# A change to a kernel

A Trainium2 kernel in raw Bass. Each change is traced through the code before it is run; then its result is given, and at the end why.

## The inputs

From the reference program:

~~~python
D_MODEL = 1024
BATCH = 1
SEQ = 1024
DEPTH = 2
QBLOCK = 128
WINDOW = 128
EPS = 1e-6
ROPE_THETA = 10000.0
MLA_HEADS = D_MODEL // 128
MLA_Q_RANK = D_MODEL // 4
MLA_KV_RANK = D_MODEL // 8
MLA_NOPE = 64
MLA_ROPE = 32
MLA_V = 64
SWA_HEADS = D_MODEL // 128
SWA_KV_HEADS = SWA_HEADS // 4
SWA_HEAD_DIM = 64
FOX_HEADS = D_MODEL // 64
FOX_HEAD_DIM = 64
FOX_WIDTH = FOX_HEADS * FOX_HEAD_DIM
FORGET_BIAS_INIT = 2.0
EVEN_WIDTH = MLA_HEADS * MLA_V + SWA_HEADS * SWA_HEAD_DIM
EVEN_SPLITS = (MLA_Q_RANK, MLA_KV_RANK, MLA_ROPE, SWA_HEADS * SWA_HEAD_DIM,
               SWA_KV_HEADS * SWA_HEAD_DIM, SWA_KV_HEADS * SWA_HEAD_DIM, EVEN_WIDTH)
ODD_SPLITS = (FOX_WIDTH, FOX_WIDTH, FOX_WIDTH, FOX_HEADS, FOX_WIDTH)
N_EVEN = (DEPTH + 1) // 2
N_ODD = DEPTH // 2
DEPTH_2 = 1
MIX_WIDTH = D_MODEL
MLSTM_WIDTH = D_MODEL // 2
MLSTM_HEADS = 4
MLSTM_HEAD_DIM = MLSTM_WIDTH // MLSTM_HEADS
CHUNK = 64
CONV_WIDTH = 4
POOL_WIDTH = MIX_WIDTH - MLSTM_WIDTH
MEM_LEN = 256
def setup_inputs(seed=0):
    out = dict(first_inputs(seed))
    for name, value in second_inputs(seed + 1).items():
        if name != "x":
            out[name + "_2"] = value
    return out
def setup_inputs(seed=0):
    import zlib
    import numpy as np
    out = dict(_drawn_inputs(seed))
    spreads = {}
    factors = {'e_g_in': 3.056,
     'e_g_q_a': 8.0,
     'e_g_kv_a': 8.0,
     'e_sinks': 36.514,
     'b_i_2': 64.0,
     'head_norm_g_2': 4.912,
     'router_bias_2': 2.912,
     'ln_moe_b_2': 2.853,
     'o_g_in': 8.0,
     'o_b_f': 5.364,
     'pool_scale_2': 3.677}
    for name, (base, spread) in spreads.items():
        noise = np.random.default_rng([zlib.crc32(name.encode()), seed]).standard_normal(out[name].shape)
        drawn = base * np.exp(spread * noise) if base else spread * noise
        out[name] = __import__('jax').numpy.asarray(drawn.astype(out[name].dtype))
    for name, factor in factors.items():
        out[name] = (out[name] * factor).astype(out[name].dtype)
    return out
~~~

## The kernel

This version passes the check below. Parts that the changes do not touch are left out, as marked.

~~~python
from contextlib import ExitStack
import concourse.bass as bass
from concourse import mybir
F32 = mybir.dt.float32
BF16 = mybir.dt.bfloat16
I32 = mybir.dt.int32
U32 = mybir.dt.uint32
ALU = mybir.AluOpType
ACT = mybir.ActivationFunctionType
AXX = mybir.AxisListType.X
MUL, ADD, SUB, MAX, MIN = ALU.mult, ALU.add, ALU.subtract, ALU.max, ALU.min
S = 1024
# ... lines 13 to 44 left out
KW = 256
class Event:
    def __init__(self, sem, base=0):
        self.sem, self.base, self.n = sem, base, 0
# ... lines 49 to 62 left out
    def wait_ge(self, event, value):
        if value > self.seen.get(id(event), 0):
            self.eng.wait_ge(event.sem, event.base + value)
            self.seen[id(event)] = value
class Chain:
    def __init__(self, eng, sem):
        self.eng, self.sem, self.n = eng, sem, 0
# ... lines 70 to 72 left out
    def done(self):
        self.eng.wait_ge(self.sem, self.n)
def program(nc, x, xt, positions, e_g_in, e_w_in, e_g_q_a, e_w_q_up, e_g_kv_a, e_w_kv_up, e_sinks, e_w_out,
# ... lines 76 to 80 left out
    with ctx:
# ... lines 82 to 84 left out
        A = ctx.enter_context(nc.sbuf_tensor("arena", [128, 52920], F32))
# ... lines 86 to 109 left out
        XB = [area(4 * KW) for _ in range(3)]
# ... lines 111 to 168 left out
        V = Waits(vec)
        C = Waits(act)
        P = Waits(pe)
        G = Waits(pool)
# ... lines 173 to 175 left out
        gs = Chain(pool, event("pool_step").sem)
        sq_done, eps_done, pow_done = event("squares_summed"), event("variance"), event("root")
        xn_done, x_turned = event("tile_normed"), event("tile_turned")
# ... lines 179 to 228 left out
        for e in (sq_done, eps_done, pow_done):
# ... lines 230 to 233 left out
        def sp_entry():
# ... lines 235 to 238 left out
            load(XB[0], x[0][0:128, :], d_x[0])
            load(CST, cst[:, 0:C_N], d_c)
            load_xt(1)
            load(XB[1], x[0][128:256, :], d_x[1])
            load_xt(2)
            load(XB[2], x[0][256:384, :], d_x[2])
            load_xt(3)
            up = e_w_kv_up[0].rearrange("p (h a c) -> a p h c", h=8, a=2)
            for t in range(3, NT):
                Y.wait_ge(sq_done, t - 2)
                load(XB[t % 3], x[0][128 * t:128 * t + 128, :], d_x[t % 3])
# ... lines 250 to 317 left out
        def rope(dst, src, tmp, t, heads):
            co = cosT[:, t:t + 1, :].to_broadcast([128, heads, 32])
            s0 = sinT[:, t:t + 1, 0:16].to_broadcast([128, heads, 16])
            s1 = sinT[:, t:t + 1, 16:32].to_broadcast([128, heads, 16])
# ... lines 322 to 326 left out
        def pe_entry():
            for i in range(NT + 1):
# ... lines 329 to 340 left out
                if i >= 1:
# ... lines 342 to 351 left out
                    P.wait_ge(pow_done, t + 1)
                    tr(bank(4 + t // 4)[:, 128 * (t % 4):128 * (t % 4) + 128],
                       XS[t][:, 2:3].to_broadcast([128, 128])).then_inc(root_spread.sem, 1)
        def act_entry_squares(t):
            C.wait_ge(d_x[t % 3], 16 * (t // 3 + 1))
            C.wait_ge(sq_done, t - 1)
            act.activation(scr(48 + 4 * (t % 2), 1024), XB[t % 3], ACT.Square, scale=1.0 / 32.0,
# ... lines 359 to 389 left out
        def dve_entry():
# ... lines 391 to 406 left out
            for i in range(NT + 1):
                if i < NT:
# ... lines 409 to 411 left out
                    vec.scalar_tensor_tensor(s[:, 2:4], XS[t][:, 1:2].to_broadcast([128, 2]), EPS, s[:, 0:2], MUL,
                                             ADD).then_inc(lat_eps.sem, 1)
                    V.wait_ge(pow_done, t + 1)
# ... lines 415 to 432 left out
        def pool_entry():
            G.wait_ge(const_done, 1)
            for t in range(2):
                G.wait_ge(eps_done, t + 1)
                root(XS[t][:, 2:3], XS[t][:, 1:2]).then_inc(pow_done.sem, 1)
            for t in range(NT):
# ... lines 439 to 441 left out
                if t + 2 < NT:
                    G.wait_ge(eps_done, t + 3)
                    root(XS[t + 2][:, 2:3], XS[t + 2][:, 1:2]).then_inc(pow_done.sem, 1)
# ... lines 445 to 507 left out
        def dve_queries():
            meet(V, entry_over)
            for i in range(NT + 1):
                if i < NT:
# ... lines 512 to 514 left out
                    co = cosT[:, i:i + 1, :].to_broadcast([128, 8, 32])
                    s0 = sinT[:, i:i + 1, 0:16].to_broadcast([128, 8, 16])
                    s1 = sinT[:, i:i + 1, 16:32].to_broadcast([128, 8, 16])
# ... lines 518 to 641 left out
        def dve_pairs(st, largest, gate, gate_ready, filler):
            for s in range(st.n + 2):
                if s < st.n:
                    largest(s)
                if 1 <= s <= st.n:
# ... lines 647 to 654 left out
                    vec.tensor_tensor(tiled(st.GR[:, i % 4, :], 2), tiled(gate(p, t), 2),
                                      a8[:, 4:6].rearrange("p (h c) -> p h c", c=1).to_broadcast([128, 2, 64]),
# ... lines 657 to 672 left out
        GE = [XB[2][:, 0:256], XB[2][:, 256:512]]
# ... lines 674 to 679 left out
        GT = [tiled(XB[0], 8), tiled(XB[1], 8)]
# ... lines 681 to 685 left out
        mla = Pairs(4, 10, 8, lambda i, h: PM[(2 * i + h) % 3], mla_turned_weights,
                    tiled(XB[2][:, 512:1024], 4), w1[:, 2560:3072])
# ... lines 688 to 801 left out
        GRS = [tiled(scr(44, 512), 4), tiled(XB[2][:, 512:1024], 4)]
# ... lines 803 to 964 left out
        def dve_swa():
            meet(V, mla_over)
            for s in range(32 + 4):
# ... lines 968 to 991 left out
                if 2 <= s <= 33:
# ... lines 993 to 998 left out
                    vec.tensor_tensor(tiled(GRS[i // 4 % 2][:, i % 4, :], 2), tiled(GT[p % 2][:, t, :], 2),
                                      a8[:, 6:8].rearrange("p (h c) -> p h c", c=1).to_broadcast([128, 2, 64]),
# ... lines 1001 to 1025 left out
        class Step:
            def __init__(self, sq):
                self.eps, self.pow, self.xn = eps_done.block(NT), pow_done.block(NT), xn_done.block(NT)
# ... lines 1029 to 1031 left out
        def load_tile(src, t, st):
            d = d_x[t % 3]
            load(XB[t % 3], src[128 * t:128 * t + 128, :], d)
# ... lines 1035 to 1048 left out
        def act_out_squares(st, i, stored):
# ... lines 1050 to 1053 left out
            act.activation(XN[i % 2], XB[i % 3], ACT.Square, scale=1.0 / 32.0,
                           accum_out=ent[i % 3][:, 0:1]).then_inc(sq_done.sem, 1)
        def dve_out_sum(st, i, xb):
            buf = XB[i % 3]
# ... lines 1058 to 1060 left out
        def dve_out_norm(st, i, gains):
            s, buf = ent[i % 3], XB[i % 3]
# ... lines 1063 to 1065 left out
            V.wait_ge(pow_done, st.pow + i + 1)
            vec.scalar_tensor_tensor(XN[i % 2], buf, s[:, 2:3], GN_O, MUL, MUL).then_inc(xn_done.sem, 1)
        xn_half = event("last_tile_half_normed")
        left_by_pool, right_by_pool, right_by_dve = lat_root, lat_normed, lat_out
        class PairStep:
            def __init__(self, sq, w, right, left, temps, made=0):
                self.eps, self.pow, self.xn = eps_done.block(NT), pow_done.block(NT), xn_done.block(NT)
# ... lines 1073 to 1117 left out
        def pe_pair_turn(st, t):
            P.wait_ge(ht_a, st.a + t)
            P.wait_ge(ht_v, st.v + t)
            whole = (xn_done, st.xn + t + 1)
            halves = st.half is not None and t == NT - 1
            turn_tile(XN[t % 2], x_turned, ready=((xn_half, st.half + 1) if halves else whole, whole))
        def pe_out_pairs(st, names, before, more=None, ahead=None, late={}, begun=0, behind=None, turned=None):
# ... lines 1125 to 1163 left out
        def act_pairs_rms(st, before, stored, made=0, ahead=None):
# ... lines 1165 to 1178 left out
        def act_pair_scale(st, t, xb):
            x_landed(C, xb, t)
            act.activation(XB[t % 3], XB[t % 3], ACT.Copy, scale=ALPHA).then_inc(st.scaled.sem, 1)
        def act_pairs_ln(st, before, xb, ahead=None, between=None, behind=None):
# ... lines 1183 to 1207 left out
        def dve_pair(st, p, i):
            n = p - st.first
            a, b, zb = XB[2 * p % 3], XB[(2 * p + 1) % 3], st.bank(p, i)
# ... lines 1211 to 1232 left out
        def dve_pairs_rms(st, names, before, xb, gains, made=0):
# ... lines 1234 to 1257 left out
        def pool_left_pair(st, p):
# ... lines 1259 to 1265 left out
            else:
                gs(pool.tensor_tensor(e[0], a21, a22, ADD))
                gs.done()
            gs(pool.tensor_tensor(e[1], e[0], a11, SUB))
            gs(pool.tensor_tensor(a21, a11, a21, SUB))
            gs.done()
            pool.tensor_tensor(e[2], a12, e[1], SUB).then_inc(st.left.sem, 1)
        def pool_pairs(st, names, before, xb, root_of, last=None):
# ... lines 1274 to 1278 left out
            for p in range(st.first, 4):
                n = p - st.first
                a, b = XB[2 * p % 3], XB[(2 * p + 1) % 3]
# ... lines 1282 to 1308 left out
        def pool_rms_root(st, i):
            s = ent[i % 3]
            G.wait_ge(eps_done, st.eps + i + 1)
            root(s[:, 2:3], s[:, 1:2]).then_inc(pow_done.sem, 1)
        def pool_ln_root(st, i):
            s = lnst[i % 3]
            G.wait_ge(eps_done, st.eps + i + 1)
            root(s[:, 15:16], s[:, 14:15]).then_inc(pow_done.sem, 1)
# ... lines 1317 to 1336 left out
        out1_over = over(res_done, xn_done, ht_a, ht_v, x_turned) + out1.over
        def sp_out1():
# ... lines 1339 to 1342 left out
            for t in range(NT):
                Y.wait_ge(res_done, out1.res + t + 1)
                sync.dma_start(x1[128 * t:128 * t + 128, :], XB[t % 3]).then_inc(d_sx[t % 3].sem, 16)
                if t + 3 < NT:
                    Y.wait_ge(xn_done, out1.xn + t + 1)
# ... lines 1348 to 1366 left out
        NLK = tiled(XB[2][:, 0:128], 8)
        ONEF = XB[2][:, 128:192]
        MX = XB[2][:, 192:200]
# ... lines 1370 to 1498 left out
        def pe_fox_unit(unit, ks=range(8)):
# ... lines 1500 to 1576 left out
        def pool_left(n):
# ... lines 1578 to 1582 left out
            gs(pool.tensor_tensor(e[0], w[1][0], w[1][1], ADD))
            gs.done()
            gs(pool.tensor_tensor(e[1], e[0], w[0][0], SUB))
            gs(pool.tensor_tensor(w[1][0], w[0][0], w[1][0], SUB))
            gs.done()
# ... lines 1588 to 1650 left out
        def pe_fox_spread_largest(u):
            for h in range(2):
                P.wait_ge(m_known, 2 * u + h + 1)
                for j in range(4):
                    m = tr(bank(4 + h)[:, 128 * j:128 * j + 128], MX[:, 4 * h + j:4 * h + j + 1].to_broadcast([128, 128]))
# ... lines 1656 to 1811 left out
        def dve_fox_move(u, h):
            g = u % 2
            V.wait_ge(m_spread, 2 * u + h + 1)
            for b, n, lo in fox_chunks(u):
                w = sx(g, h, b, lo, n)
                vec.tensor_tensor(w, w, tiled(bank(4 + h)[:, lo:512], 1).to_broadcast([128, n, 512 - lo]),
# ... lines 1818 to 1834 left out
        def dve_fox():
# ... lines 1836 to 1843 left out
            lf, e, zz = LC[0:16, :], NLC[0:16, :], XB[2][0:16, :]
# ... lines 1845 to 1856 left out
            vec.tensor_scalar(XB[2][:, 0:128], bank(5)[:, 0:128], -1.0, None, MUL).then_inc(lc_out.sem, 1)
# ... lines 1858 to 1889 left out
        def pool_fox():
# ... lines 1891 to 1893 left out
            for u in range(FOX_STEPS):
# ... lines 1895 to 1897 left out
                for h in range(2):
                    for i, (b, n, lo) in enumerate(fox_chunks(u)):
# ... lines 1900 to 1902 left out
                        for c in range(b, b + n):
                            s, su = sx(g, h, c, lo)[:, 0, :], SU[h][:, lo:512]
                            if c == 0:
                                if g == 0:
                                    gs(pool.tensor_copy(su, s))
                                continue
                            if c > 1 or g == 0:
                                gs.done()
                            m = pool.tensor_tensor(su, sx(g, h, 0, 0)[:, 0, :] if g and c == 1 else su, s, ADD)
                            if c < 4 * g + 3:
                                gs(m)
# ... lines 1914 to 1923 left out
        out2_over = over(res_done, xn_done, ht_a, ht_v, x_turned) + out2.over
        def sp_out2():
# ... lines 1926 to 1928 left out
            for t in range(NT):
                Y.wait_ge(xn_done, out2.xn + t + 1)
# ... lines 1931 to 2200 left out
        def dve_mix_gates_1():
# ... lines 2202 to 2237 left out
            vs(vec.tensor_tensor(g3(32), tiled(dif, 8), mp3.to_broadcast([4, 8, 128]), ADD))
            so3 = SO[0:4, :].rearrange("p (t c) -> p t c", c=1)
            vs(vec.tensor_tensor(g3(96), g3(0), so3.to_broadcast([4, 8, 128]), ADD))
# ... lines 2241 to 2245 left out
        def dve_mix_states():
            V.wait_ge(gate_act, 2)
            so_b = tiled(SO[0:4, :], 1).to_broadcast([4, 4, 8])
# ... lines 2249 to 2486 left out
        lnst = [stats(18) for _ in range(3)]
# ... lines 2488 to 2495 left out
        def sp_out_ln(st, src, *dst, late=None):
            for t in range(NT):
                if t == NT - 1 and late is not None:
                    late()
                Y.wait_ge(xn_done, st.xn + t + 1)
# ... lines 2501 to 2504 left out
        def dve_layer_norm(st, t, gains, stored, per):
            s, buf, xn = lnst[t % 3], XB[t % 3], XN[t % 2]
# ... lines 2507 to 2511 left out
            V.wait_ge(pow_done, st.pow + t + 1)
            vs.done()
            if t == NT - 1:
                vec.scalar_tensor_tensor(xn[:, 0:512], xn[:, 0:512], s[:, 15:16], BN_L[:, 0:512], MUL,
                                         ADD).then_inc(xn_half.sem, 1)
                vec.scalar_tensor_tensor(xn[:, 512:1024], xn[:, 512:1024], s[:, 15:16], BN_L[:, 512:1024], MUL,
                                         ADD).then_inc(xn_done.sem, 1)
            else:
                vec.scalar_tensor_tensor(xn, xn, s[:, 15:16], BN_L, MUL, ADD).then_inc(xn_done.sem, 1)
        def dve_pairs_ln(st, names, before, gains, stored, per=16):
# ... lines 2522 to 2525 left out
            for p in range(4):
# ... lines 2527 to 2535 left out
                dve_layer_stats(lnst[2 * p % 3], XB[2 * p % 3])
# ... lines 2537 to 2540 left out
                dve_layer_stats(lnst[(2 * p + 1) % 3], XB[(2 * p + 1) % 3])
# ... lines 2542 to 2550 left out
        out3_over = over(res_done, xn_done, ht_a, ht_v, x_turned) + out3.over
# ... lines 2552 to 2640 left out
        def pool_cross():
# ... lines 2642 to 2650 left out
            for n in range(4):
# ... lines 2652 to 2655 left out
                gs(pool.tensor_tensor(e[0], a21, a22, ADD))
                gs.done()
                gs(pool.tensor_tensor(e[1], e[0], a11, SUB))
                gs(pool.tensor_tensor(a21, a11, a21, SUB))
                gs.done()
# ... lines 2661 to 2811 left out
        out4_over = over(res_done, xn_done, ht_a, ht_v, x_turned, r_done) + out4.over
# ... lines 2813 to 2932 left out
        def dve_route():
# ... lines 2934 to 2942 left out
            for n_, (lo, hi) in enumerate(((0, 112), (112, 128))):
# ... lines 2944 to 2948 left out
                vs(vec.tensor_tensor(v3(SEL_[:, lo:hi], 16), v3(SCO[:, lo:hi], 16),
                                     tiled(RBs, 1).to_broadcast([128, (hi - lo) // 16, 16]), ADD))
# ... lines 2951 to 2955 left out
            for i, at in ((0, 0), (1, 3), (2, 5)):
                n = 3 - i
                vs(vec.tensor_tensor(two[:, :, at:at + n], s4[:, :, i:i + 1].to_broadcast([128, 32, n]), s4[:, :, i + 1:4], ADD))
# ... lines 2959 to 2963 left out
            vs(vec.tensor_tensor(v3(EQ, 4), v3(TT, 4), v3(GM, 1).to_broadcast([128, 8, 4]), ALU.is_equal))
            vs(vec.tensor_tensor(v3(NE, 4), v3(TT, 4), v3(GM, 1).to_broadcast([128, 8, 4]), ALU.is_lt))
            b4 = BT.rearrange("p (g i j) -> p g i j", i=4, j=3)
            for i in range(3):
                n = 3 - i
                one = s4[:, :, i:i + 1].to_broadcast([128, 32, n])
# ... lines 2970 to 2982 left out
            vec.scalar_tensor_tensor(v3(CHB, 4), v3(RK, 4), 1.5, v3(IGr, 1).to_broadcast([128, 32, 4]), ALU.is_lt,
# ... lines 2984 to 2989 left out
            eb = tiled(CST[:, C_EB:C_EB + 16], 1).to_broadcast([128, 8, 16])
            vs(vec.tensor_tensor(v3(SLOT, 16), v3(POS, 16), eb, ADD))
            vs(vec.scalar_tensor_tensor(v3(TMP, 16), v3(POS, 16), 127.5, tiled(SIDE, 1).to_broadcast([128, 8, 16]), ALU.is_gt,
                                        MUL))
            vs(vec.scalar_tensor_tensor(v3(OVER, 16), v3(POS, 16), LIMIT - 0.5, tiled(BEYOND, 1).to_broadcast([128, 8, 16]),
# ... lines 2995 to 3012 left out
            vec.tensor_tensor(v3(BLK, 32), tiled(IO[:, 0:32], 1).to_broadcast([128, 16, 32]),
                              v3(COL, 1).to_broadcast([128, 16, 32]), ALU.is_equal).then_inc(r_lo.sem, 1)
            vs(vec.scalar_tensor_tensor(LO, COL, -128.0, D12, MUL, ADD))
            vs.done()
            for i_ in range(4):
                vec.tensor_tensor(v3(ROW[:, 512 * i_:512 * i_ + 512], 128), tiled(IO, 1).to_broadcast([128, 4, 128]),
                                  v3(LO[:, 4 * i_:4 * i_ + 4], 1).to_broadcast([128, 4, 128]),
                                  ALU.is_equal).then_inc(r_row.sem, 1)
                if i_ == 0:
                    V.wait_ge(r_lo, 1)
                    vec.tensor_tensor(tiled(WHERE, 16)[:, :, 0:32], tiled(BLK, 16),
                                      v3(HIC, 1).to_broadcast([128, 16, 32]), MUL).then_inc(r_lo.sem, 1)
# ... lines 3025 to 3050 left out
            vs(vec.tensor_tensor(v3(GWt, 16), v3(GWt, 16), v3(GM, 1).to_broadcast([128, 8, 16]), MUL))
            for i_ in range(2):
                vs(vec.tensor_tensor(v3((TMP, FAR)[i_], 16), v3(SLOT, 16),
                                     v3(D12[:, 8 * i_:8 * i_ + 8], 1).to_broadcast([128, 8, 16]), ALU.is_equal))
# ... lines 3055 to 3061 left out
        def dve_slot_gates():
            parts = [rb(16) for _ in range(3)]
            left = G12
            for i_ in range(3):
# ... lines 3066 to 3071 left out
                vec.tensor_tensor(v3(GATE3, 96)[:, :, 32 * i_:32 * i_ + 32], tiled(BLK, 16),
                                  v3(parts[i_], 1).to_broadcast([128, 16, 32]), MUL).then_inc(r_grow.sem, 1)
# ... lines 3074 to 3081 left out
        XT = [tiled(a, 8) for a in [A[:, 12288 + 1280 * i:13568 + 1280 * i] for i in range(3)]
              + [A[:, 6144:7424], scr(14, 1280), scr(19, 1280)]]
        d_xg = [event(f"rows_landed_{i}") for i in range(4)]
        d_put = [event(f"rows_added_to_tokens_{i}") for i in range(3)]
        xg_turned, xt_a, xt_v = event("rows_turned"), event("rows_out_by_act"), event("rows_out_by_dve")
        gu_half, gu_done, ge_exp, ht_done = event("gate_projected"), event("up_projected"), event("gate_tanh"), event("hidden")
        dn_done, ys_a, ys_v = event("down_projected"), event("down_out_by_act"), event("down_out_by_dve")
        g_moe = d_g.block(32)
        QUAD = [0] * 4 + [1] * 4 + [None] + [2] * 4 + [3] * 4
        FIRST = [0, 4, 9, 13]
        TURNS = {n_: [("m", n_ + 1)] for n_ in range(ITEMS - 1)}
        TURNS_IN = {2: ("s", 1), 7: ("s", 2), 11: ("s", 3)}
        TURNED = [("m", 0), ("s", 0)]
        for n_ in range(ITEMS - 1):
            TURNED += TURNS[n_] + ([TURNS_IN[n_]] if n_ in TURNS_IN else [])
        DOWN = []
        for n_ in range(ITEMS):
            DOWN += [("m", n_)] + ([("s", QUAD[n_])] if QUAD[n_] is not None and n_ == FIRST[QUAD[n_]] + 3 else [])
        ROWS = 5
        PUTS = len(DOWN) - ROWS
        def block_column(b):
            return ORDER[b[1]] if b[0] == "m" else 16 + b[1]
        def last_down(x):
            return DOWN.index(("m", x) if QUAD[x] is None else ("s", QUAD[x])) + 1
        def column(i):
            return block_column(DOWN[i])
        def puts_of(b, n):
            return 16 * len([i for i in range(n) if i % 3 == b])
        def puts_in_front(i):
            b = DOWN[i]
            q = b[1] if b[0] == "s" else QUAD[b[1]]
            return {0: 0, 1: 5, None: 10, 2: 11}[q]
        def put_landed(eng, i):
            eng.wait_ge(d_put[i % 3], puts_of(i % 3, i + 1))
        def gather(j):
            c = block_column(TURNED[j])
            G.wait_ge(xg_turned, 2 * (j - 3))
            pool.indirect_dma_start(out=XG[j % 4], out_offset=None, in_=x4,
                                    in_offset=bass.IndirectOffsetOnAxis(ap=IDX[:, c:c + 1].bitcast(U32), axis=0),
                                    bounds_check=S - 1, oob_is_err=False
                                    ).then_inc(d_xg[j % 4].sem, 16)
        UNITS = NT + ROWS
        mean_known, last_sq, last_gain = root_spread.again(), ht_n.again(), root_out.again()
        n_eps, n_pow, n_xn = eps_done.block(UNITS), pow_done.block(UNITS), xn_done.block(UNITS)
        mean_known.block(UNITS)
        last_sq.block(UNITS)
        d_in = [d.again() for d in (*d_x, *d_sn, *d_xt[0:3])]
        d_out = d_wa.again()
        for j_, d_ in enumerate(d_xg):
            d_.block(16 * len([j for j in range(len(TURNED)) if j % 4 == j_]))
        d_base = [d.again() for d in d_xg] + [event("last_rows_landed")]
        FREE = [[WR[turns[i]][:, 1024 * k:1024 * k + 1024] for k in range(4)] for i in (1, 2)]
        def unit(u):
            if u < NT:
                return scr(56, 1024) if u == 0 else FREE[0][u - 1] if u < 5 else FREE[1][u - 5]
            return YS[(PUTS + u - NT) % 3] if u < NT + 3 else A[:, 1024 * (u - NT - 3):1024 * (u - NT - 2)]
        def units_at(x, place):
            return {(14, "turned"): (0, 1), (15, "gated"): (2,), (15, "turned"): (3,), (16, "gated"): (5,),
                    (16, "turned"): (6,)}.get((x, place), ())
        def units_behind(i):
            return {PUTS + 1: (4,), PUTS + 2: (7, 8), PUTS + 3: (9,)}.get(i, ())
        def load_unit(t):
            load(unit(t), x5[128 * t:128 * t + 128, :], d_in[t])
        def store_unit(t):
            Y.wait_ge(xn_done, n_xn + t + 1)
            sync.dma_start(out[0][128 * t:128 * t + 128, :], unit(t)).then_inc(d_out.sem, 16)
        def act_unit(u):
            a = lnst[u % 3]
            if u < NT:
                C.wait_ge(d_in[u], 16)
            else:
                C.wait_ge(ys_v, PUTS + u - NT + 1)
            C.wait_ge(xn_done, n_xn + u - 2)
            C.wait_ge(last_sq, u)
            act.activation(XB[2], unit(u), ACT.Copy, scale=-1.0 / D, accum_out=a[:, 1:2]).then_inc(mean_known.sem, 1)
            C.wait_ge(mean_known, u + 1)
            act.activation(XB[2], unit(u), ACT.Square, bias=a[:, 1:2], accum_out=a[:, 2:3]).then_inc(last_sq.sem, 1)
        def dve_unit_gain(u):
            a = lnst[u % 3]
            V.wait_ge(d_g, g_moe + 32)
# ... lines 3162 to 3168 stand in the diff
        def dve_unit(u):
            dve_unit_gain(u)
            if u:
                dve_unit_out(u - 1)
        def dve_rows_added(i):
            c, z = column(i), unit(i - PUTS + NT)
            V.wait_ge(dn_done, i + 1)
            V.wait_ge(d_base[i - PUTS], 16)
            for h in range(2):
                m = vec.scalar_tensor_tensor(z[:, 512 * h:512 * h + 512], bank((2, 6)[i % 2] + h), GSL[:, c:c + 1],
                                             z[:, 512 * h:512 * h + 512], MUL, ADD)
            m.then_inc(ys_v.sem, 1)
        def pool_unit_root(u):
            a = lnst[u % 3]
            G.wait_ge(eps_done, n_eps + u + 1)
            root(a[:, 4:5], a[:, 3:4]).then_inc(pow_done.sem, 1)
        def all_put(eng):
            for b in range(3):
                eng.wait_ge(d_put[b], puts_of(b, PUTS))
        def pool_unit_rows(r):
            c = column(PUTS + r)
            all_put(G)
            G.wait_ge(dn_done, PUTS)
            pool.indirect_dma_start(out=unit(NT + r), out_offset=None, in_=x5[0:S, :],
                                    in_offset=bass.IndirectOffsetOnAxis(ap=IDX[:, c:c + 1].bitcast(U32), axis=0),
                                    bounds_check=S - 1, oob_is_err=False
                                    ).then_inc(d_base[r].sem, 16)
        def pool_unit_put(r):
            c = column(PUTS + r)
            G.wait_ge(d_out, 128)
            G.wait_ge(xn_done, n_xn + NT + r + 1)
            pool.indirect_dma_start(out=out[0], out_offset=bass.IndirectOffsetOnAxis(
                ap=IDX[:, c:c + 1].bitcast(U32), axis=0), in_=unit(NT + r), in_offset=None,
                bounds_check=S - 1, oob_is_err=False).then_inc(d_put[(PUTS + r) % 3].sem, 16)
        def pool_put(i):
            c = column(i)
            G.wait_ge(ys_a, i + 1)
            G.wait_ge(ys_v, i + 1)
            for b in range(3):
                G.wait_ge(d_put[b], puts_of(b, puts_in_front(i)))
            pool.indirect_dma_start(out=x5, out_offset=bass.IndirectOffsetOnAxis(
                ap=IDX[:, c:c + 1].bitcast(U32), axis=0), in_=YS[i % 3], in_offset=None,
                bounds_check=S - 1, oob_is_err=False, compute_op=ADD).then_inc(d_put[i % 3].sem, 16)
        def downs_in(x):
            return [] if x < 1 else [i for i, b in enumerate(DOWN) if b == ("m", x - 1) or (b[0] == "s" and x - 1 == FIRST[b[1]] + 3)]
        def turns_in(x):
            return [TURNED.index(b) for b in TURNS.get(x, []) + ([TURNS_IN[x]] if x in TURNS_IN else [])]
        def pool_moe():
            for d, n in x4_stored:
                G.wait_ge(d, n)
            meet(G, out4_over)
            G.wait_ge(r_index, 1)
            for j in range(6):
                gather(j)
            for x in range(ITEMS):
                for j in turns_in(x):
                    if j + 4 < len(TURNED):
                        gather(j + 4)
                for i in downs_in(x):
                    if i < PUTS:
                        pool_put(i)
            pool_unit_rows(0)
            pool_unit_rows(1)
            for u in range(NT + 1):
# ... lines 3233 to 3238 stand in the diff
                pool_unit_put(r)
        def sp_moe():
            meet(Y, out4_over)
            for d, n in x4_stored:
                Y.wait_ge(d, n)
            Y.wait_ge(r_done, NT)
            Y.wait_ge(xg_turned, 4)
            for x in range(2, 5):
                load_down(x)
            load(XB[0], row(ln_moe_g_2[0]), d_g)
            load(XB[1], row(ln_moe_b_2[0]), d_g)
            for x in range(1, ITEMS):
                if x + 3 < ITEMS:
                    Y.wait_ge(gu_done, x)
                    load_expert(x + 3)
                if 5 <= x < 14:
                    Y.wait_ge(gu_done, x)
                    Y.wait_ge(dn_done, last_down(x - 5))
                    load_down(x)
            Y.wait_ge(dn_done, last_down(11))
            all_put(Y)
            load_down(14)
            load_unit(0)
            Y.wait_ge(gu_done, 14)
            for t in range(1, 4):
                load_unit(t)
            load_down(15)
            load_unit(4)
            load_down(16)
            Y.wait_ge(gu_done, 15)
            for t in range(5, NT):
                load_unit(t)
            for t in range(NT):
                store_unit(t)
        def pe_moe_turn(j):
            P.wait_ge(d_xg[j % 4], 16 * (j // 4 + 1))
            if j != 1:
                P.wait_ge(xt_a, j)
                P.wait_ge(xt_v, j)
            turn_tile(XG[j % 4], xg_turned, turned_bank(j), turned_bank(j) + 1)
        def turned_bank(j):
            return 2 if j == 1 else 4
        def pe_moe_down(x):
            for i in downs_in(x + 1):
                P.wait_ge(ys_a, min(i - 1, PUTS))
                P.wait_ge(ys_v, i - 1)
                if DOWN[i][0] == "m":
                    wd = tiled(WD[x % 5], 2)
                    P.wait_ge(ht_done, x + 1)
                    P.wait_ge(d_d[x % 5], 16 * (x // 5 + 1))
                    for n in range(2):
                        for k in range(2):
                            m = mm(bank((2, 6)[i % 2] + n), HTs[x % 6][:, NS * k:NS * k + 128], wd[:, k, 512 * n:512 * n + 512],
                                   k == 0, k == 1)
                        if n == 0 and x + 1 in TURNS_IN:
                            pe_moe_turn(TURNED.index(TURNS_IN[x + 1]))
                else:
                    for n in range(2):
                        for k in range(2):
                            for q in range(4):
                                y = FIRST[DOWN[i][1]] + q
                                m = mm(bank((2, 6)[i % 2] + n)[32 * q:32 * q + 32, :],
                                       HTs[y % 6][:, NS * k + 128:NS * k + 160],
                                       tiled(WD[y % 5], 2)[:, k, 512 * n:512 * n + 512], k == 0, k == 1)
                m.then_inc(dn_done.sem, 1)
        def rows_of(x):
            return 128 if QUAD[x] is None else NS
        def pe_moe():
            meet(P, out4_over)
            P.wait_ge(r_exp, 2)
            P.wait_ge(r_index, 1)
            for j in range(2):
                pe_moe_turn(j)
            for x in range(ITEMS + 1):
                if x < ITEMS:
                    landed(P, f"expert {x}")
                    need = max(TURNED.index(b) + 1 for b in [("m", x)] + ([("s", QUAD[x])] if x in FIRST else []))
                    P.wait_ge(xt_a, need)
                    P.wait_ge(xt_v, need)
                    P.wait_ge(ht_done, x)
# ... lines 3319 to 3425 left out
        fb_mean, fb_sq, fb_eps, fb_pow, fb_xn = (e.again() for e in (mean_known, last_sq, eps_done, pow_done, xn_done))
# ... lines 3427 to 3435 left out
        def sp_all():
            rows_put(Y)
            Y.wait_ge(d_out, 128)
            Y.wait_ge(xn_done, n_xn + UNITS)
# ... lines 3440 to 3483 left out
        def act_all():
# ... lines 3485 to 3495 left out
            for t in range(NT):
                C.wait_ge(fb_xn, t)
                C.wait_ge(fb_sq, t)
                act.activation(XB[2], OTf[t], ACT.Copy, scale=-1.0 / D, accum_out=lnst[0][:, 1:2]).then_inc(fb_mean.sem, 1)
                C.wait_ge(fb_mean, t + 1)
                act.activation(XB[2], OTf[t], ACT.Square, bias=lnst[0][:, 1:2], accum_out=lnst[0][:, 2:3]).then_inc(fb_sq.sem, 1)
        def pool_all():
            for t in range(NT):
                G.wait_ge(fb_eps, t + 1)
                root(lnst[0][:, 4:5], lnst[0][:, 3:4]).then_inc(fb_pow.sem, 1)
        def dve_all():
# ... lines 3507 to 3525 left out
            for t in range(NT):
                a, o = lnst[0], HT[:, t, :]
                V.wait_ge(fb_mean, t + 1)
                vf(vec.scalar_tensor_tensor(o, OTf[t], a[:, 1:2], XB[0], ADD, MUL))
# ... lines 3530 to 3533 left out
                vec.scalar_tensor_tensor(o, o, a[:, 4:5], XB[1], MUL, ADD).then_inc(fb_xn.sem, 1)
# ... lines 3535 to 3690 left out
~~~

## The check

Each version is built for the chip and then run in the instruction-level simulator with its race detector on. The run must end, and the outputs must be finite and agree with the reference within bounds. A version can fail by a data race, a semaphore race, a deadlock, NaN or inf, wrong values, a read of memory that it has not written, or a refusal by the build. The simulator fills memory that was never written with NaN and refuses most reads of bytes that still belong to an earlier tile. The race detector takes semaphore waits and drains, with what follows from them, as order. Queue order serves between TensorE's matmuls and transposes, except in the row-tile case below; on another engine it does not order a compute instruction's write after an earlier compute instruction's read, whatever the distance. It also counts as data races, when nothing orders them, two engines on one PSUM bank and 32-partition quadrant, reads included; two matmuls from different row tiles of one tiling mode into one bank and quadrant; and two Pool instructions in which different Q7 cores both read or both write the same 16 partitions, the cores being counted from each operand's start partition. A wait on an engine's compute instruction covers its earlier compute instructions. Most reads of SBUF or PSUM bytes last written under another tensor's name are refused, padding included.

## Change 1, to the kernel above

~~~diff
--- before.py
+++ after.py
@@ -3162,7 +3162,18 @@
             V.wait_ge(last_sq, u + 1)
             vec.tensor_scalar(a[:, 3:4], a[:, 2:3], 1.0 / D, LN_EPS / ALPHA ** 2, MUL, ADD).then_inc(eps_done.sem, 1)
             vec.scalar_tensor_tensor(unit(u), unit(u), a[:, 1:2], XB[0], ADD, MUL).then_inc(last_gain.sem, 1)
+        BY_POOL = (1, 4)
+        def pool_unit_out(u):
+            G.wait_ge(pow_done, n_pow + u + 1)
+            G.wait_ge(last_gain, u + 1)
+            gs(pool.tensor_tensor(unit(u), unit(u), lnst[u % 3][:, 4:5].to_broadcast([128, 1024]), MUL))
+            gs.done()
+            G.wait_ge(xn_done, n_xn + u)
+            pool.tensor_tensor(unit(u), unit(u), XB[1], ADD).then_inc(xn_done.sem, 1)
         def dve_unit_out(u):
+            if u in BY_POOL:
+                return
+            V.wait_ge(xn_done, n_xn + u)
             V.wait_ge(pow_done, n_pow + u + 1)
             V.wait_ge(last_gain, u + 1)
             vec.scalar_tensor_tensor(unit(u), unit(u), lnst[u % 3][:, 4:5], XB[1], MUL, ADD).then_inc(xn_done.sem, 1)
@@ -3233,6 +3244,8 @@
                 pool_unit_root(u)
                 if u + 2 < ROWS:
                     pool_unit_rows(u + 2)
+                if u in BY_POOL:
+                    pool_unit_out(u)
             for r in range(ROWS):
                 if r + 1 < ROWS:
                     pool_unit_root(NT + 1 + r)
~~~

### Trace

1. Hunks in order.
 - New `BY_POOL = (1, 4)` and `pool_unit_out(u)`: Pool waits on `pow_done`, `last_gain` and `xn_done`. It multiplies `unit(u)` in place by `lnst[u % 3][:, 4:5]`, adds `XB[1]`, and increments `xn_done`. `gs` (pool_step) is used in between.
 - `dve_unit_out(u)`: returns for u in (1, 4), and otherwise gains `V.wait_ge(xn_done, n_xn + u)`.
 - `pool_moe`: `pool_unit_out(u)` is called after `pool_unit_root(u)` and the optional `pool_unit_rows(u + 2)`.
 No PSUM, new buffer or new semaphore is involved.

2. Count of `xn_done`. Before, DVE made one increment per unit. After, unit 0 is DVE, 1 Pool, 2 and 3 DVE, 4 Pool, and 5 to 12 DVE (UNITS = 8 + 5 = 13). The total is still 13, so `n_xn + UNITS` in `sp_all` is still reached.

3. Can increments from two engines land in the wrong order and satisfy a wait early? Unit 1: Pool waits for n_xn+1 before its incrementing add. Unit 2: DVE waits for n_xn+2, which needs Pool's increment. Unit 3: DVE waits for n_xn+3. Unit 4: Pool waits for n_xn+4. Unit 5: DVE waits for n_xn+5. Each increment therefore starts only after all earlier ones, and n_xn+k always means units 0 to k-1. The wait cache compares `value > self.seen...`, and the values rise, so none that matters is skipped. At u = 0 the wait is for n_xn, the level the block starts at; `act_unit(2)` already waited for exactly that. The semaphore race question closes.

4. Deadlock, first trips. The DVE order is gain(0); gain(1), out(0); gain(2), nothing for 1; gain(3), out(2). Pool at u = 1 does root(1), rows(3), then out(1). Out(1) needs pow n_pow+2 (Pool's own root(1)), last_gain 2 (gain(1)) and xn n_xn+1 (out(0)). Both DVE pieces sit in `dve_unit(1)` and neither waits on Pool's out(1). DVE out(2) then waits for n_xn+2, which Pool supplies.

5. Does Pool reach u = 1 without needing a later DVE unit? Before its loop it runs `pool_unit_rows(0)`, with `all_put` and `dn_done` at PUTS. With ITEMS = 17 (the length of `QUAD`), `DOWN` has 17 + 4 = 21 entries, so PUTS = 16. Index 15 is `("s", 2)`, computed after item 12. `units_at` puts units 0 and 1 at item 14 and unit 3, whose call issues out(2), at (15, "turned"). The down work that Pool wants does not depend on them.

6. The other direction: DVE's `dve_rows_added` waits on `d_base[r]`. Rows 0 and 1 are issued before the loop, row 2 at u = 0, row 3 at u = 1 ahead of out(1), and row 4 at u = 2 behind out(1). Index 20 needs row 4. Out(1) needs only DVE units 0 and 1, which stand at item 14, while index 20 belongs to item 16. No cycle.

7. Middle trip, u = 4. `units_behind(17) = (4,)`, so gain(4) and out(3) follow row index 17, which needs `d_base[1]`, issued long before. Pool's out(4) needs last_gain 5 and n_xn+4, both given by `dve_unit(4)`. Next DVE does gain(5), then gain(6) and out(5), the latter waiting for n_xn+5. ACT's `act_unit(5)` wants n_xn+3 (out(2)), `act_unit(6)` wants n_xn+4, and `act_unit(7)` wants n_xn+5 from Pool. Pool's root(5) comes after out(4), but gain(5) does not need root(5). Closed. Last trips: u = 5 to 8 run only roots, and 9 to 12 use `pool_unit_put` as before.

8. Data order of `unit(1)`. Load by SP on `d_in[1]`; ACT Copy and Square read it, then `last_sq`; DVE waits for `last_sq` and writes the gain form, then `last_gain`. Pool's `G.wait_ge(last_gain, u + 1)` stands before the multiply. The SP store waits for n_xn+2, made by Pool's final add. No gap.

9. Same-engine hazard on Pool. The multiply writes `unit(u)` and the add reads and rewrites it. The Trainium skill (GPSIMD Engine Reference) says consecutive Pool instructions are no barrier between cores and asks for a completion wait. `gs(...)` followed by `gs.done()` supplies that wait; the body of `Chain.__call__` is left out, but `done` waits for `self.n` and the same pairing appears in `pool_left_pair`. All operands start at partition 0, so each core keeps its own 16 partitions.

10. Does Pool see the shift row in `XB[1]`? It is loaded by SP on `d_g`, and Pool has no wait on `d_g`. DVE waits with `V.wait_ge(d_g, g_moe + 32)` in `dve_unit_gain`, before the gain instruction that increments `last_gain`. Pool's wait on `last_gain` therefore carries the load with it, both 16s being in the 32. ACT's scratch output goes to `XB[2]`, not `XB[1]`. Closed.

11. Reuse of `lnst[1]` by unit 4. The root column 4:5 is written by Pool root(1) and read by Pool's multiply after `pow_done` n_pow+2. It is rewritten by root(4), with `gs.done()` for the multiply standing between, so the write after read is ordered by a wait and not by queue order. ACT writes columns 1:2 and 2:3 for unit 4 only after n_xn+2. DVE writes 3:4 after `last_sq` 5, which follows from that. The same holds for unit 7 after out(4), through n_xn+5.

12. And `lnst` slots whose column is read by DVE, such as slot 2, read by out(2) and rewritten by root(5)? Pool waits for eps n_eps+6. DVE's eps(5) comes after out(2) in the queue, and a wait on an engine's compute instruction covers its earlier compute instructions. Unchanged and closed.

13. Legality. Pool `tensor_tensor` takes two SBUF tensors. `[128, 1]` broadcast to `[128, 1024]` is a zero step along the free dimension, with partitions still in dim 0, as the SBUF page demands. `unit(1)` and `unit(4)` are slices `WR[...][:, 0:1024]` and `[:, 3072:4096]`, shape [128, 1024], and `XB[1]` is 4 * 256 = 1024 wide. No PSUM operand appears. Contention with DVE for the shared port costs only time.

14. Values. DVE computed (gain form) * rstd + shift; Pool computes the product, then adds `XB[1]`, in the same order of operations. A rounding difference at most. The gain and the negated mean are already in `unit(u)` from the gain instruction.

15. Weighing. Sharing `xn_done` between two engines is the risky idea, and both sides serialise it by `n_xn + u`. The riskiest new access is Pool's read of `XB[1]` with no wait of its own on `d_g`, closed by `G.wait_ge(last_gain, u + 1)` behind DVE's `d_g` wait. The left-out lines (the body of `Chain`, the placement of units on DVE and ACT) leave a small remainder. The forecast is that the version passes.

Verdict before the run: it passes the check (chance of passing: 91 in 100).

### Result

The version passed the check. It also gave the right result on a Trainium2 chip.

## Why change 1 passed

A near version was refused by the build:

~~~text
ValueError: I-17067: Engine Pool is invalid for TensorScalarPtr instruction. Must be DVE. A scalar_tensor_tensor runs only on the Vector engine (DVE), and the compiler refuses the program. Use nc.vector.scalar_tensor_tensor
  line 3627, in program: pool_program()
  line 3622, in pool_program: pool_moe()
  line 3246, in pool_moe: pool_unit_out(u)
  line 3170, in pool_unit_out: pool.scalar_tensor_tensor(unit(u), unit(u), lnst[u % 3][:, 4:5], XB[1], MUL, ADD).then_inc(xn_done.sem, 1)
~~~

From that version to this one:

~~~diff
--- before.py
+++ after.py
@@ -3163,10 +3163,12 @@
             vec.tensor_scalar(a[:, 3:4], a[:, 2:3], 1.0 / D, LN_EPS / ALPHA ** 2, MUL, ADD).then_inc(eps_done.sem, 1)
             vec.scalar_tensor_tensor(unit(u), unit(u), a[:, 1:2], XB[0], ADD, MUL).then_inc(last_gain.sem, 1)
-        BY_POOL = (1, 3, 5)
+        BY_POOL = (1, 4)
         def pool_unit_out(u):
             G.wait_ge(pow_done, n_pow + u + 1)
             G.wait_ge(last_gain, u + 1)
+            gs(pool.tensor_tensor(unit(u), unit(u), lnst[u % 3][:, 4:5].to_broadcast([128, 1024]), MUL))
+            gs.done()
             G.wait_ge(xn_done, n_xn + u)
-            pool.scalar_tensor_tensor(unit(u), unit(u), lnst[u % 3][:, 4:5], XB[1], MUL, ADD).then_inc(xn_done.sem, 1)
+            pool.tensor_tensor(unit(u), unit(u), XB[1], ADD).then_inc(xn_done.sem, 1)
         def dve_unit_out(u):
             if u in BY_POOL:
~~~

The near version stopped in the build at `pool.scalar_tensor_tensor(...)`: the message says "Engine Pool is invalid for TensorScalarPtr instruction. Must be DVE". That engine rule comes from the message. This version gives Pool only two `tensor_tensor` instructions, a multiply by a `[128, 1]` column broadcast to `[128, 1024]` and an add of `XB[1]`.

The split makes the add depend on the multiply, so `gs(...)` and `gs.done()` put a completion wait between them. The refusal shows nothing about that pair; a version without the wait was not run.

The place most easily broken is `xn_done`, now incremented by two engines while SP and ACT count it. `G.wait_ge(xn_done, n_xn + u)` on Pool and `V.wait_ge(xn_done, n_xn + u)` on DVE chain the 13 increments, so each value stands for one set of finished units. In the printed order neither engine waits on a later unit of the other: `pool_unit_out(1)` needs only DVE's gain of unit 1 and output of unit 0. The load of `XB[1]` reaches Pool through `last_gain`, because DVE waits on `d_g` before that increment. The near version also used `(1, 3, 5)`; its refusal says nothing about either choice of units. The chip result was right as well.

The trace in hindsight. The forecast was right. Steps 3 and 4 decided the counting and the deadlock question, step 10 the read of `XB[1]`, step 13 the operands. Step 7 is false in "9 to 12 use `pool_unit_put`": `ROWS` is 5 and the put takes `unit(NT + r)`, so units 8 to 12 are put; only the roots issued in that loop run from 9 to 12. Nothing rests on it. Step 13 checked shapes and memories but named no rule on which instructions Pool accepts; the build settles that `tensor_tensor` with this broadcast is taken. Step 9 rested on the left-out `Chain` body, step 5 on `ITEMS` being 17, and steps 5 to 7 on the left-out code that places units; the passes settle these for this program.

To carry over. When part of a step moves from DVE to Pool, check that Pool accepts each instruction, since `scalar_tensor_tensor` is refused there, and that a completion wait stands between the pieces it is split into. Where both engines then increment one counted semaphore, check that every increment a wait does not count is ordered after that wait or after the increments it counts, which waiting for the previous count ensures here, and that neither needs a later unit of the other.
